# A change to a kernel

A Trainium2 kernel in Tile. Each change is traced through the code before it is run; then its result is given, and at the end why.

## The reference

~~~python
import numpy as np
def setup_inputs():
    m, k, n = 4096, 4096, 4096
    return {
        "a": np.random.randn(m, k).astype(np.float32),
        "b": np.random.randn(k, n).astype(np.float32),
        "alpha": np.float32(0.01),
    }
def reference(a: np.ndarray, b: np.ndarray, alpha: np.float32) -> np.ndarray:
    x = np.matmul(a, b)
    return np.where(x > 0, x, alpha * x)
import numpy as _np_drawn
_drawn = setup_inputs
def setup_inputs():
    _np_drawn.random.seed(242238721)
    return _drawn()
~~~

## The kernel

This version passes the check below. Parts that the changes do not touch are left out, as marked.

~~~python
from contextlib import ExitStack
import concourse.bass as bass
import concourse.tile as tile
from concourse import mybir
from concourse._compat import with_exitstack
from concourse.masks import make_identity
P = 128
DT = mybir.dt.float16
BF16 = mybir.dt.bfloat16
FP32 = mybir.dt.float32
U32 = mybir.dt.uint32
SQUARE = mybir.ActivationFunctionType.Square
I32 = mybir.dt.int32
ADD = mybir.AluOpType.add
SUB = mybir.AluOpType.subtract
MULT = mybir.AluOpType.mult
MAX = mybir.AluOpType.max
MIN = mybir.AluOpType.min
LE = mybir.AluOpType.is_le
GE = mybir.AluOpType.is_ge
X = mybir.AxisListType.X
XY = mybir.AxisListType.XY
KC = 8
KW = KC * P
KU = 4
RUNS = [2, 1]
NT = 512
MT = 4
RM = MT * P
TURNS = [[0], [0, 1], [1, 2, 3], [2, 3]]
CACHED = 2
LAST = 1
OTHERS = (0, 3)
KEPT_T = {CACHED: 1, 0: 2, 3: 2}
EVEN = 4.0
GREATEST = 1e7
LEAST = 1.0
@with_exitstack
def kernel_body(
    ctx: ExitStack,
    tc: tile.TileContext,
    a: bass.AP,
    b: bass.AP,
    alpha,
    out: bass.AP,
):
    nc = tc.nc
    M, K = a.shape
    K2, N = b.shape
    assert K == K2 == KU * KW
    alpha = float(alpha)
    G = M // (2 * RM)
    J = N // (2 * NT)
    small_pool = ctx.enter_context(tc.tile_pool(name="small", bufs=1))
    a_pool = ctx.enter_context(tc.tile_pool(name="ablk", bufs=2))
    x_pool = ctx.enter_context(tc.tile_pool(name="x", bufs=3))
    b_pool = ctx.enter_context(tc.tile_pool(name="bblk", bufs=2))
    a16_pool = ctx.enter_context(tc.tile_pool(name="a16", bufs=3))
    c_pool = ctx.enter_context(tc.tile_pool(name="c", bufs=2))
    dram_pool = ctx.enter_context(tc.tile_pool(name="kept", bufs=1, space=bass.MemoryType.DRAM))
    psum_pool = ctx.enter_context(tc.tile_pool(name="psum", bufs=1, space=bass.MemoryType.PSUM))
    ident = small_pool.tile([P, P], DT, name="ident")
    make_identity(nc, ident)
    ctx.enter_context(tc.manual_schedule())
    w = small_pool.tile([P, NT], DT, name="w")
    nc.vector.memset(w, 0.0)
    x = small_pool.tile([P, 8], FP32, name="x")
    nc.vector.memset(x, 0.0)
    b_two = [x_pool.tile([P, KC // 2, 2 * NT], FP32, name="b_in", tag="x") for _ in range(2)]
    b_in = [b_two[c // 4][:, c % 4, :] for c in range(KC)]
    a_in = x_pool.tile([P, MT, KW], FP32, name="a_in", tag="x")
    per = KC // RUNS[0]
    src = b[:per * P, :2 * NT].rearrange("(p c) n -> p c n", p=P)
    half = per * P // 2
    nc.sync.dma_start(a_in[:, 0, :half], a[:P, :half])
    nc.scalar.dma_start(a_in[:, 0, half:2 * half], a[:P, half:2 * half])
    nc.scalar.dma_start(b_in[0][:, :NT], src[:, 0, :NT])
    nc.sync.dma_start(b_in[0][:, NT:], src[:, 0, NT:])
    nc.scalar.activation(x, x, SQUARE)
    wp = psum_pool.tile([P, NT], FP32, name="wp", tag="ps3")
    for _ in range(11):
        nc.tensor.matmul(wp, w[:, :P], w, start=True, stop=True)
    at = {}
    bt = {}
    def new_a(g, h, u):
        if (g, h, u) not in at:
            tag = f"a{h + 1}{u // 2 + 1}"
            at[g, h, u] = a_pool.tile([P, KC // 2, RM, 2], DT, name=tag, tag=tag)
        return at[g, h, u]
    def new_b(j, u, nt):
        if (j, u, nt) not in bt:
            tag = f"b{u // 2 + 1}{nt + 1}"
            bt[j, u, nt] = b_pool.tile([P, KC, NT], DT, name=tag, tag=tag)
        return bt[j, u, nt]
    def load_a(row, k0, kw, tiles, to, dt=DT):
        kc = kw // P
        held = []
        def fetch():
            a16 = a16_pool.tile([P, 4 * tiles, kw // 4], dt, name="a16")
            for q in range(4):
                src = a[row:row + tiles * P, k0 + q * kw // 4:k0 + (q + 1) * kw // 4]
                nc.gpsimd.dma_start(a16[32 * q:32 * q + 32], src.rearrange("(g i) w -> i g w", i=32))
            held.append(a16)
        def turn(t0=0, t1=tiles):
            parts = to(t0, t1)
            n = kc // 2 // len(parts)
            src = (held[0][:, 4 * t0:4 * t1, :].rearrange("p g w -> p (g w)").bitcast(U32)
                   .rearrange("p (g j c) -> p g c j", j=32, c=kc // 2))
            for i, part in enumerate(parts):
                nc.vector.transpose(
                    part.rearrange("p c m e -> p c (m e)").bitcast(U32)
                    .rearrange("p c (g i) -> p g c i", i=32),
                    src[:, :, i * n:(i + 1) * n, :],
                )
        turn.held = held
        return fetch, turn
    def pieces_a(g, h, u, urgent=False):
        if u >= 2 or g:
            return [whole_half(g, h, mt, u // 2) for mt in range(MT) if u % 2 == 0]
        tiles = 2 * RUNS[u]
        kw = KW // RUNS[u]
        def piece(mt, tiles, r):
            def to(t0, t1):
                rows = slice((mt + t0) * P, (mt + t1) * P)
                return [new_a(g, h, u)[:, r * kw // P // 2:(r + 1) * kw // P // 2, rows, :]]
            row = ((g * 2 + h) * MT + mt) * P
            return load_a(row, u * KW + r * kw, kw, tiles, to)
# ... lines 128 to 131 left out
    def whole_half(g, h, mt, half):
        def to(t0, t1):
            rows = slice((mt + t0) * P, (mt + t1) * P)
            return [new_a(g, h, 2 * half + k)[:, :, rows, :] for k in range(2)]
        return load_a(((g * 2 + h) * MT + mt) * P, half * 2 * KW, 2 * KW, 1, to)
    def rows_of(mat, u, c, wide, whole):
        if u >= 2 or whole:
            per = 2 * KC
            k0 = u // 2 * 2 * KW
            c += u % 2 * KC
        else:
            per = KC // RUNS[u]
            k0 = u * KW + c // per * per * P
        return mat[k0:k0 + per * P, :].rearrange("(p c) n -> p c n", p=P)[:, c % per:c % per + wide, :]
    def b_rows(j, u, c, wide, nt=None, whole=False):
        n0 = j * 2 * NT + (nt or 0) * NT
        return rows_of(b[:, n0:n0 + (2 * NT if nt is None else NT)], u, c, wide, whole)
    def load_b(j, u, c, wide, nt):
        nc.gpsimd.dma_start(new_b(j, u, nt)[:, c:c + wide, :], b_rows(j, u, c, wide, nt))
    def place(g, h, mt, j, nt):
        row = ((g * 2 + h) * MT + mt) * P
        col = (j * 2 + nt) * NT
        return out[row:row + P, col:col + NT]
    def places(g, h, mt, j, nt):
        row = ((g * 2 + h) * MT + mt) * P
        col = (j * 2 + nt) * NT
        return out[row:row + 2 * P, col:col + NT].rearrange("(m p) n -> p m n", p=P)
    def plain(t):
        return t.rearrange("p c m e -> p (c m e)").rearrange("p (c m) -> p c m", c=KC)
    def a_cols(t, c, mt, is_plain=False):
        rows = slice(mt * P, (mt + 1) * P)
        return plain(t)[:, c, rows] if is_plain else t[:, c // 2, rows, c % 2]
    def new_bank(i):
        return psum_pool.tile([P, NT], FP32, name="ps", tag=f"ps{i}")
    stats = small_pool.tile([P, 3, 2, 16], FP32, name="stats")
# ... lines 167 to 169 left out
    class Measure:
        def __init__(self, which, parts, pairs, room=None):
            self.which, self.parts, self.pairs, self.room = which, parts, pairs, room
            self.held = []
        def place(self, n):
            if self.room is not None:
                return self.room[n] if isinstance(self.room, list) else self.room[:, n]
            return a16_pool.tile([P, 2048], BF16, name="sq", tag="a16")
        def square(self, n):
            to = self.place(n)
            nc.scalar.activation(to, self.parts[n], SQUARE)
            self.held.append(to)
        def begin(self):
            for n in range(3):
                self.square(n)
        def end(self):
            total, *more = self.held[:3]
            nc.vector.tensor_add(total, total, more[0])
            if len(self.held) == 3:
                self.square(3)
            nc.vector.tensor_add(total, total, more[1])
            nc.vector.tensor_add(total, total, self.held[3])
            fold(self.which, total, self.place(2), self.pairs)
    def fold(which, total, turned, pairs, weight=1.0):
        n = 1024
        nc.vector.tensor_add(total[:, :n], total[:, :n], total[:, n:2 * n])
        if not pairs:
            n = 512
            nc.vector.tensor_add(total[:, :n], total[:, :n], total[:, n:2 * n])
        nc.vector.transpose(turned[:, :n].bitcast(U32), total[:, :n].bitcast(U32))
        r = small_pool.tile([P, 16], FP32, name="r")
# ... lines 201 to 210 left out
    class MeasureFirst(Measure):
        def end(self):
            for pairs, n in ((False, 0), (True, 2)):
                if n:
                    self.square(3)
                total = self.held[n]
                nc.vector.tensor_add(total, total, self.held[n + 1])
                fold(self.which, total, self.held[n + 1], pairs, 2.0)
    def halves(t):
        t = t.rearrange("p x y -> p (x y)") if len(t.shape) == 3 else t.rearrange("p c m e -> p (c m e)")
        return [t[:, :2048], t[:, 2048:]]
    def mm(ps, h, u, mt, nt, c, first, last):
        nc.tensor.matmul(
            ps, a_cols(at[0, h, u], c, mt, (h, u) == (0, 0)), bt[0, u, nt][:, c, :],
            start=first, stop=last,
        )
# ... lines 227 to 235 left out
    for i, (_, h, u, _, _) in enumerate(steps):
        made = pieces_a(0, h, u, i == 1) if i else []
        more = []
        if u not in seen:
            more = [lambda u=u, c=c, nt=nt: load_b(0, u, c, 2, nt)
                    for c in range(0, KC, 2) for nt in range(2)]
# ... lines 242 to 249 left out
    def leaky(t):
        nc.vector.scalar_tensor_tensor(t, t, alpha, t, op0=MULT, op1=MAX if alpha <= 1 else MIN)
    def spill(t, h, mt, banks):
        for nt in range(2):
            kept = part[h][:, mt, nt * NT:(nt + 1) * NT]
            if t == 0:
                if nt:
                    nc.vector.tensor_copy(kept, banks[mt, nt])
                else:
                    nc.scalar.copy(kept, banks[mt, nt])
            else:
                nc.vector.tensor_add(kept, banks[mt, nt], kept)
    def leave_first(h, mt):
        kept = part[h][:, mt, :]
        leaky(kept)
        row = (h * MT + mt) * P
        if h == 0:
            nc.sync.dma_start(out[row:row + P, :2 * NT], kept)
        else:
            stores.append((out[row:row + P, :2 * NT], kept))
    runs = RUNS[0]
    rw = per * P
    a_rounded = a_pool.tile([P, MT, KW], DT, name="a_rounded", tag="a22")
# ... lines 273 to 275 left out
    for what, i, *more in order:
        if what == "a":
# ... lines 278 to 280 left out
            if (i, r) != (0, 0):
                nc.sync.dma_start(a_in[:, i:i + tiles, k], src)
        elif i:
            nc.sync.dma_start(b_in[i], b_rows(0, 0, i, 1)[:, 0, :])
    a0 = new_a(0, 0, 0)
    both = []
    def round_a(i, r, tiles):
        k = slice(r * rw, (r + 1) * rw)
        nc.vector.tensor_copy(a_rounded[:, i:i + tiles, k], a_in[:, i:i + tiles, k])
    def turn_a(i, r, tiles):
# ... lines 291 to 294 left out
        else:
            tag = "ps7" if r else f"ps{4 + i}"
            turned = psum_pool.tile([P, per, 2 if r else 1, P], DT, name="turned", tag=tag)
# ... lines 298 to 311 left out
    def round_b(i):
        for nt, copy in ((0, nc.scalar.copy), (1, nc.vector.tensor_copy)):
            copy(new_b(0, 0, nt)[:, i, :], b_in[i][:, nt * NT:(nt + 1) * NT])
    there = {"a": [], "b": []}
    waiting = []
    late = []
    banks = {}
    open_bank = {"late": False}
    def mm0(mt, c, nt, stop=False):
        if (mt, nt) == (MT - 1, 1) and not open_bank["late"]:
            late.append(c)
            return
        started = (mt, nt) in banks
        if not started:
            banks[mt, nt] = new_bank(2 * mt + nt)
        mm(banks[mt, nt], 0, 0, mt, nt, c, not started, stop)
    def work(keep=0):
        now = waiting[:len(waiting) - keep]
        del waiting[:len(now)]
        for nt in range(2):
            for mt, c in now:
                mm0(mt, c, nt)
    def ahead(n):
        return next(m for m in range(len(order) - n) if order[n + 1 + m][0] == "b")
# ... lines 336 to 358 left out
    room = x_pool.tile([P, 4, KC // 2 * RM], BF16, name="room", tag="x")
    part[0] = x_pool.tile([P, MT, 2 * NT], FP32, name="part", tag="x")
    for fetch in fetches[1]:
        fetch()
    for nt in range(2):
# ... lines 364 to 374 left out
    c_rooms = [c_pool.tile([P, 2048], BF16, name="sq", tag=f"c{n % 2}") for n in range(4)]
    first_columns = [
        Measure(1, halves(bt[0, 0, nt]) + halves(bt[0, 1, nt]), False, places)
        for nt, places in enumerate((room, c_rooms))]
    for i in range(1, len(steps)):
        t, h, u, first, last = steps[i]
        head = 0 if not new[i] else KC // 2 if last else KC
        groups = [([(mt, c) for c in range(head) for mt in range(MT)], None)]
        if i == 4:
# ... lines 384 to 398 left out
        if first:
            banks = {(mt, nt): new_bank(2 * mt + nt) for mt in range(MT) for nt in range(2)}
            if h not in part:
                part[h] = x_pool.tile([P, MT, 2 * NT], FP32, name="part", tag="x")
        for g, (todo, leaves) in enumerate(groups):
            for mt, c in todo:
                for nt in range(2):
                    mm(banks[mt, nt], h, u, mt, nt, c, first and c == 0, last and c == KC - 1)
            if i == 5 and g > 1:
                spill(t, h, leaves, banks)
            for piece, turn in enumerate(following):
                if where[piece] == g:
                    turn()
            if leaves is not None and (i != 5 or g == 1):
                spill(t, h, leaves, banks)
            if leaves is not None and t and i != 5:
                leave_first(h, leaves)
        if i == 3:
            for m in first_columns:
                m.begin()
        if i == 4:
            for m in first_columns:
                m.end()
        if i == 5:
            for mt in range(MT):
                leave_first(h, mt)
        if i == 5:
            first_measure = Measure(0, halves(at[0, 1, 0]) + halves(at[0, 1, 1]), True, room)
            first_measure.begin()
            last_columns = [
                Measure(1, halves(bt[0, 2, nt]) + halves(bt[0, 3, nt]), False, places)
                for nt, places in enumerate((room, c_rooms))]
            for n in range(4):
                last_columns[1].square(n)
        if i == 6:
            first_measure.end()
            for n in range(4):
                last_columns[0].square(n)
    last_columns[0].end()
    kept = dram_pool.tile([2, KU * KW, NT], DT, name="kept")
    kept_t = {(name, j): dram_pool.tile([2, P, KC * NT], DT, name=f"kept_{name}_{j}")
              for name in ("t3", "t2") for j in KEPT_T}
    kept_half = {j: dram_pool.tile([2, 2, P, KC * NT], DT, name=f"kept_half{j}") for j in (LAST, *OTHERS)}
    regions = [(0, j) for j in range(1, J)]
    regions += [(g, j) for g in range(1, G) for j in ([2, 0, 3, 1] if g < G - 1 else [2, 0, 1, 3])]
    def fetch_b(i, quads, ks):
        if i >= len(regions):
            return
        for half, nt in quads:
            for k in ks:
                fetch_unit(i, 2 * half + k, nt)
    def move_t(name, j, t, k, out, queue=nc.sync):
        ends = kept_t[name, j][k], t.rearrange("p c n -> p (c n)")
        queue.dma_start(*(ends if out else ends[::-1]))
    def fetch_unit(i, u, nt, later=False):
        g, j = regions[i]
        half = u // 2
        t = b_pool.tile([P, KC, NT], DT, name="b", tag=f"b{half + 1}{nt + 1}")
        have_b[i, u, nt] = t
        if later:
            nc.vector.memset(t[:, :1, :1], 0.0)
        if g > KEPT_T.get(j, G) and (half, nt) == (0, 1):
            move_t("t3", j, t, u, False)
        elif g and j == CACHED:
            nc.sync.dma_start(t, rows_of(kept[nt], u, 0, KC, True))
        elif half and (g and j == LAST or g > 1 and j in OTHERS):
            nc.sync.dma_start(t.rearrange("p c n -> p (c n)"), kept_half[j][u - 2, nt])
        else:
            for c in range(0, KC, 4):
                nc.gpsimd.dma_start(t[:, c:c + 4, :], b_rows(j, u, c, 4, nt, g > 0))
            if j == CACHED:
                wide = KC // (RUNS + [1, 1])[u]
                for c in range(0, KC, wide):
                    nc.sync.dma_start(rows_of(kept[nt], u, c, wide, False), t[:, c:c + wide, :])
    have_b = {(0, u, nt): bt[1, u, nt] for u in range(2) for nt in range(2)}
    s = {}
    whole_s = {}
    first_a = at[0, 0, 0]
    def flat(t):
        if t is first_a:
            return plain(t).rearrange("p (c e) m -> p c m e", e=2)
        return t.rearrange("p c m e -> p (c m e)")
    def like(t, other):
        return t if other is first_a else t.rearrange("p c m e -> p (c m e)")
    def a_sum(to, x0, x1, op):
        if x0 is first_a or x1 is first_a:
            f = lambda t: flat(t) if t is first_a else t
        else:
            f = flat
        nc.vector.tensor_tensor(f(to), f(x0), f(x1), op)
    def new_s(g, name):
        t = whole_s[g, name] = x_pool.tile([P, 2, KC // 2, RM, 2], DT, name=name, tag="x")
        for k in range(2):
            s[g, name, k] = t[:, k]
        return t
    def sum_a(g, name):
        blk = lambda h, half, k: at[g, h, 2 * half + k]
        if name != "s3" and (g, name, 0) not in s:
            new_s(g, name)
        for k in range(2):
            if name == "s1":
                a_sum(s[g, "s1", k], blk(1, 0, k), blk(1, 1, k), ADD)
            elif name == "s2":
                a_sum(s[g, "s2", k], s[g, "s1", k], blk(0, 0, k), SUB)
            elif name == "s3":
                s[g, "s3", k] = blk(1, 0, k)
                a_sum(s[g, "s3", k], blk(0, 0, k), blk(1, 0, k), SUB)
            else:
                a_sum(s[g, "s4", k], blk(0, 1, k), s[g, "s2", k], SUB)
    def operand(g, name, k):
        if name[0] == "s":
            return s[g, name, k]
        return at[g, int(name[1]) - 1, 2 * (int(name[2]) - 1) + k]
    def b_sum(to, x0, x1, op):
        f = lambda t: t.rearrange("p c n -> p (c n)")
        nc.vector.tensor_tensor(f(to), f(x0), f(x1), op)
    def measure(i, which, x, y):
        if which:
            tiles = [have_b[i, 2 * x + k, y] for k in ((1, 0) if regions[i][0] else (0, 1))]
        else:
            tiles = [at[regions[i][0], x, 2 * y + k] for k in range(2)]
        parts = halves(tiles[0]) + halves(tiles[1])
        if tiles[0] is first_a:
            return MeasureFirst(which, parts, None)
        return Measure(which, parts, not which)
    junk = small_pool.tile([P, NT], BF16, name="junk")
    rows_made = []
    def square_rows(piece, n, to):
        for q in range(4):
            nc.scalar.activation(junk, piece[:, q, :], SQUARE, accum_out=to[:, 4 * n + q:4 * n + q + 1])
    def note_rows(but=0):
        while len(rows_made) > but:
            r = rows_made.pop(0)
            for n, op in enumerate((MAX, MIN, ADD)):
                nc.vector.tensor_tensor(stats[:, n, 0], stats[:, n, 0], r, op)
    def judge(line):
        ends = small_pool.tile([P, 3, 2], FP32, name="ends")
        for n, op in enumerate((MAX, MIN, ADD)):
            nc.vector.tensor_reduce(ends[:, n], stats[:, n], axis=X, op=op)
        lines = dram_pool.tile([P, 6], FP32, name="lines")
        nc.sync.dma_start(lines, ends.rearrange("p n w -> p (n w)"))
        nc.sync.dma_start(line, lines.rearrange("p k -> (p k)").rearrange("(o k) -> o k", o=1))
        yield
        by = line.rearrange("o (p n w) -> o n w p", n=3, w=2)
        most, least, total, ok, more = (
            small_pool.tile([1, 2], FP32, name=name) for name in ("most", "least", "total", "ok", "more"))
        for t, n, op in ((most, 0, MAX), (least, 1, MIN), (total, 2, ADD)):
            nc.vector.tensor_reduce(t, by[:, n], axis=X, op=op)
        nc.vector.tensor_scalar(more, least, EVEN, None, op0=MULT)
        nc.vector.tensor_tensor(ok, most, more, LE)
        for t, limit, op in ((most, GREATEST, LE), (least, LEAST, GE), (total, 1e30, LE)):
            nc.vector.tensor_scalar(more, t, limit, None, op0=op)
            nc.vector.tensor_tensor(ok, ok, more, MULT)
        good = small_pool.tile([1, 1], I32, name="good")
        nc.vector.tensor_tensor(good, ok[:, :1], ok[:, 1:], MULT)
        yield good
    A11, A12, A22 = (0, 0, 0), (0, 0, 1), (0, 1, 1)
    B11, B12, B21, B22 = ((1, half, nt) for half in range(2) for nt in range(2))
    EARLY = {
        (1, 3): [B11], (1, 1): [B11], (2, 3): [B21], (2, 1): [B12], (3, 1): [B21],
    }
    MEASURED = {
# ... lines 561 to 563 left out
    PRODUCTS = [("a11", 0, 0), ("a12", 1, 0), ("s2", 0, 0), ("s3", 0, 1), ("s1", 0, 0), ("a22", 1, 0), ("s4", 1, 1)]
    HALF = NT // 2
    QUARTER = KC * HALF
    kept_s2 = dram_pool.tile([2, P, KC * RM], DT, name="kept_s2")
    kept_q = {name: dram_pool.tile([4, P, QUARTER], DT, name=f"kept_q{name}") for name in ("a22", "s4", "s1")}
    FIRST = {(2, 0), (2, 3), (3, 0), (3, 1), (3, 3)}
    kept_s3 = dram_pool.tile([P, QUARTER], DT, name="kept_s3")
    kept_x21 = {name: dram_pool.tile([P, QUARTER], DT, name=f"kept_x{name}") for name in ("a22", "s4")}
    side = 0
    def a_quarter(t):
        return t.rearrange("p (c m e) -> p c m e", m=HALF, e=2)
    def b_quarter(t):
        return t.rearrange("p (c n) -> p c n", n=HALF)
    def quarters_of_b(i, half, nt):
        return {(k, n): have_b[i, 2 * half + k, nt][:, :, n * HALF:(n + 1) * HALF]
                for k in range(2) for n in range(2)}
    def quarters_of_a(g, name):
        return {(h, k): operand(g, name, k)[:, :, h * HALF:(h + 1) * HALF, :] for h in range(2) for k in range(2)}
    def t3_of_b(y):
        nc.vector.tensor_tensor(y[0, 1], y[1, 1], y[0, 1], SUB)
    def sums_of_b(y, to, some=(2, 4, 1)):
        tt = nc.vector.tensor_tensor
        f = lambda n: b_quarter(to[n])
        if 2 in some:
            tt(f(2), y[0, 1], y[0, 0], ADD)
        if 4 in some:
            tt(f(4), y[1, 0], f(2), SUB)
        if 1 in some:
            tt(f(1), y[1, 1], f(2), SUB)
    def sums_of_a(g, name, room, some=(1, 2, 3, 4), made=None):
        x = {key: q.rearrange("p c m e -> p c (m e)") for key, q in quarters_of_a(g, name).items()}
        made = {} if made is None else made
        def make(n, x0, x1, op):
            if n not in some:
                return
            made[n] = room(n)
            f = lambda t: made[t].rearrange("p (c m) -> p c m", m=2 * HALF) if isinstance(t, int) else x[t]
            nc.vector.tensor_tensor(f(n), f(x0), f(x1), op)
            nc.sync.dma_start(kept_q[name][n - 1], made[n])
        make(1, (1, 0), (1, 1), ADD)
        make(2, 1, (0, 0), SUB)
        make(3, (0, 0), (1, 0), SUB)
        make(4, (0, 1), 2, SUB)
    def x21(g, name):
        return operand(g, name, 0)[:, :, HALF:, :]
    def by_chunk(t):
        return t.rearrange("p c m e -> p c (m e)") if len(t.shape) == 4 else t.rearrange("p (c m) -> p c m", m=2 * HALF)
    def keep_x21(g, name):
        if g < G - 1:
            nc.sync.dma_start(by_chunk(kept_x21[name]), by_chunk(x21(g, name)))
    def load_x21(g, name):
        if g:
            for c in range(KC // 2):
                nc.sync.dma_start(by_chunk(x21(g, name))[:, c], by_chunk(kept_x21[name])[:, c])
    def sums_of_s3(g, some, room=None):
        x = {key: by_chunk(q) for key, q in quarters_of_a(g, "s3").items()}
        rooms = s3_rooms(g)
        sx = {n: by_chunk(room) for n, room in rooms.items()}
        for n in some:
            if n == 4:
                sx[4] = by_chunk(room)
            x0, x1, op = {1: (x[1, 0], x[1, 1], ADD), 2: (sx[1], x[0, 0], SUB),
                          3: (x[0, 0], x[1, 0], SUB), 4: (x[0, 1], sx[2], SUB)}[n]
            nc.vector.tensor_tensor(sx[n], x0, x1, op)
            if n == 4:
                nc.sync.dma_start(kept_s3, room)
    def s3_rooms(g):
        return {1: x21(g, "a22"), 2: x21(g, "s4"), 3: x21(g, "s3")}
    def load_sums(name, to, which, queue=nc.sync):
        for n in which:
            queue.dma_start(to[n], kept_q[name][n - 1])
    def quarter_product(xq, yq, to, first=False, by_row=False, banks=1):
        order = [(c, m) for c in range(KC) for m in range(2)]
        if by_row:
            order = [(c, m) for m in range(2) for c in range(KC)]
        for c, m in order:
            rows = slice(m * P, (m + 1) * P)
            nc.tensor.matmul(
                to[m], xq[:, c // 2, rows, c % 2], yq[:, c, :],
                start=first and c == 0 and m < banks, stop=c == KC - 1, skip_group_check=True,
            )
    def into(bank):
        return [bank[:, m * HALF:(m + 1) * HALF] for m in range(2)]
    def pair(bank):
        return bank.rearrange("p (m n) -> p m n", m=2)
    def new_a16(_=None):
        return a16_pool.tile([P, QUARTER], DT, name="q16", tag="a16")
    def load_s2(g, k, later=False):
        t = s[g, "s2", k]
        if later:
            nc.vector.memset(t[:, 0, :1, :1], 0.0)
        nc.sync.dma_start(t.rearrange("p c m e -> p (c m e)"), kept_s2[k])
    def keep_s2(g):
        for k in range(2):
            nc.sync.dma_start(kept_s2[k], s[g, "s2", k].rearrange("p c m e -> p (c m e)"))
    def next_a(g, h, half):
        made = [p for k in range(2) for p in pieces_a(g, h, 2 * half + k)]
        return made
    in_quarters = False
    Y, Z = [4, 5, 6, 7], [0, 1, 2, 3]
    for i, (g, j) in enumerate(regions):
        ks = (1, 0) if in_quarters else (0, 1)
        late_s2 = in_quarters
        final = i == len(regions) - 1
        turning = i + 1 < len(regions) and regions[i + 1][0] != g
        B = lambda half, nt, k: have_b[i, 2 * half + k, nt]
        in_first = (g, j) in FIRST
        if in_first:
            shared_bank = Z[1]
            Y, Z = [Z[2], Z[3], Y[0], Z[0]], [Y[1], Y[2], Z[1], Y[3]]
        else:
            Y, Z = Z, Y
        def keep_half(some=(0, 1)):
            for nt in some:
                for k in ks:
                    nc.sync.dma_start(kept_half[j][k, nt], B(1, nt, k).rearrange("p c n -> p (c n)"))
        def product(n, banks, first):
            name, half, nt = PRODUCTS[n]
            if in_first:
                for k in ks:
                    for q in (0, 1, 3, 2):
                        for c in range(KC):
                            for m, to in enumerate(into(banks[q])):
                                nc.tensor.matmul(
                                    to, a_cols(operand(g, name, k), c, q // 2 * 2 + m),
                                    B(half, nt, k)[:, c, q % 2 * HALF:(q % 2 + 1) * HALF],
                                    start=False, stop=(k, c) == (ks[-1], KC - 1), skip_group_check=True,
                                )
                return
            ks_here = (0, 1) if n == 0 and second_of_group else ks
            todo = [(k, c) for k in ks_here for c in range(KC)]
            order = [(mt, k, c) for k, c in todo for mt in range(MT)]
            if n == 0 or n == 2 and in_fourth:
                order[-16:] = [(mt, k, c) for mt in range(MT) for k, c in todo[-4:]]
            elif n == 1:
                order[:16] = [(mt, k, c) for mt in range(MT) for k, c in todo[:4]]
            if n == 0 and late_s2:
                order = [(mt, k, c) for k in ks_here for mts in ((0, 1), (2, 3)) for c in range(KC) for mt in mts]
            for mt, k, c in order:
                t = operand(g, name, k)
                nc.tensor.matmul(
                    banks[mt], a_cols(t, c, mt, t is first_a), B(half, nt, k)[:, c, :],
                    start=first and (k, c) == todo[0], stop=(k, c) == todo[-1], skip_group_check=not first,
                )
        def new_c(side):
            pairs = [c_pool.tile([P, 2, NT], FP32, name="c", tag=f"c{side}") for _ in range(2)]
            return pairs, [pairs[mt // 2][:, mt % 2, :] for mt in range(MT)]
        def onto(y, r, n):
            if in_first:
                return into(y[2 * r + n])
            return [y[2 * r + m][:, n * HALF:(n + 1) * HALF] for m in range(2)]
        def pieces(pairs, banks):
            if in_first:
                return [(pairs[q // 2][:, :, q % 2 * HALF:(q % 2 + 1) * HALF], pair(banks[q])) for q in range(4)]
            return [(pairs[mt // 2][:, mt % 2, :], banks[mt]) for mt in range(MT)]
        def keep(banks, side):
            pairs, kept = new_c(side)
            for to, bank in pieces(pairs, banks):
                nc.scalar.copy(to, bank)
            return pairs, kept
        def add_pieces(pairs, banks):
            for to, bank in pieces(pairs, banks):
                nc.vector.tensor_add(to, bank, to)
        def fourth_in_quarters(banks, tq, sx):
            pairs, kept = new_c(side)
            b = quarters_of_b(i, 0, 1)
            x = quarters_of_a(g, "s3")
            one, other, third, fourth = banks
            t = lambda n: b_quarter(tq[n])
            block = lambda r, n: pairs[r][:, :, n * HALF:(n + 1) * HALF]
            quarter_product(x[0, 1], b[1, 0], into(fourth), True)
            quarter_product(x[0, 0], b[0, 0], into(one), True)
            nc.scalar.copy(block(0, 0), pair(one))
            quarter_product(x[1, 1], t(4), into(third), True)
            nc.scalar.copy(block(1, 0), pair(third))
            quarter_product(sx[2], t(2), into(one))
            nc.scalar.copy(block(0, 1), pair(one))
# ... lines 741 to 778 left out
            def copied(r, n, bank):
                room = pairs[r][:, :, n * HALF:(n + 1) * HALF]
                nc.scalar.copy(room, pair(bank))
                return room
            def more(r, n, room):
                if in_first:
                    nc.vector.tensor_add(pair(y[2 * r + n]), pair(y[2 * r + n]), room)
                    return
                for m, to in enumerate(onto_y(r, n)):
                    nc.vector.tensor_add(to, to, room[:, m])
# ... lines 789 to 813 left out
        def sixth_in_quarters(pairs, banks, v_pairs, v, y, tq, sq):
# ... lines 815 to 821 left out
            def more(r, n, t):
                block = pairs[r][:, :, n * HALF:(n + 1) * HALF]
                nc.vector.tensor_add(block, pair(t), block)
            def following(n, room=None):
                next_s[n] = new_a16() if room is None else room
                load_sums("s4", next_s, (n,), nc.scalar)
# ... lines 828 to 842 left out
            next_t[4] = tq[2]
            if not final:
                sums_of_b(y7, next_t, (4,))
            quarter_product(sx(3), b[0, 1], into(chain))
            nc.scalar.copy(one, chain)
            more(1, 1, chain)
            following(1, sq.get("last"))
            quarter_product(sx(4), b[1, 1], into(other))
            more(0, 1, other)
            following(3, sq.get("room"))
            quarter_product(x[1, 1], t(4), into(one))
            more(1, 0, one)
# ... lines 855 to 884 left out
        def nothing():
            while True:
                yield
# ... lines 888 to 948 left out
            def more(mt, n, bank):
                nc.vector.tensor_add(part(kept[mt], n), bank, part(kept[mt], n))
# ... lines 951 to 980 left out
        def add(acc, banks):
            for to, bank in zip(acc, banks):
                nc.vector.tensor_add(to, bank, to)
        def add_v():
            for to, more in zip(u2_pairs, v_pairs):
                f = lambda t: t.rearrange("p m n -> p (m n)")
                nc.vector.tensor_add(f(to), f(to), f(more))
        def leave(pairs, h, nt, some=(0, 1)):
            for r, t in enumerate(pairs):
                if r not in some:
                    continue
                leaky(t.rearrange("p m n -> p (m n)"))
                nc.sync.dma_start(places(g, h, 2 * r, j, nt), t)
        if i == 0:
            for u, nt in ((2, 0), (2, 1), (3, 0), (3, 1)):
# ... lines 996 to 1005 left out
        def fetch_a(h, half, n):
            if n == 0:
                coming["rows", h, half] = small_pool.tile([P, 16], FP32, name="rows", tag=f"rows{half}")
            coming[h, half][n][0]()
        def square_a(h, half, n):
            square_rows(coming[h, half][n][1].held[0], n, coming["rows", h, half])
            if n == MT - 1:
                rows_made.append(coming["rows", h, half])
        def turn_a_in(h, half, n):
            coming[h, half][n][1]()
            square_a(h, half, n)
        def bring_a(h, half, some=range(MT)):
            if turning:
                for n in some:
                    fetch_a(h, half, n)
                    turn_a_in(h, half, n)
        y = [new_bank(Y[mt]) for mt in range(MT)]
        z = [None if in_first and mt == 2 else new_bank(Z[mt]) for mt in range(MT)]
        middle, late_ones, fifth, sixth = MEASURED.get((g, j), (None, [], None, None))
        middle = middle and measure(i, *middle)
        late_ones = [measure(i, *x) for x in late_ones]
        first_of_group = i == 0 or regions[i - 1][0] != g
        in_quarters = g > 0 and not turning
        in_fourth = in_quarters and not first_of_group
        next_first = not final and regions[i + 1] in FIRST
        second_of_group = in_fourth and regions[i - 2][0] != g
        early = [measure(i, *block) for block in EARLY.get((g, j), [])]
        have_t2 = g > KEPT_T.get(j, G)
        at_once, afterwards = ([], early) if in_first or have_t2 else (early[:1], early[1:])
        for m in at_once:
            m.begin()
        if first_of_group and g:
            keep_s2(g)
        if in_first:
            shared = new_bank(shared_bank)
            first_in_quarters(y, shared, z, first_t, first_s)
            new_s(g, "s2")
            load_s2(g, ks[0])
        else:
            product(0, y, True)
        if second_of_group:
            sums_of_s3(g, (2,))
        for m in at_once:
            m.end()
        if not in_first:
            for mt in range(MT):
                nc.scalar.copy(z[mt], y[mt])
        if second_of_group:
            sums_of_a(g, "s1", new_a16)
        if have_t2:
            for k in ks:
                t = have_b[i, k, 0] = b_pool.tile([P, KC, NT], DT, name="b", tag="b11")
                move_t("t2", j, t, k, False, nc.scalar)
        for m in afterwards:
            m.begin()
            if have_t2:
                m.end()
        if middle:
            middle.begin()
        for k in ks:
            if have_t2:
                if late_s2:
                    load_s2(g, ks[1], True)
                break
            b_sum(B(0, 1, k), B(1, 1, k), B(0, 1, k), SUB)
            if late_s2 and k == ks[0]:
                load_s2(g, ks[1], True)
            b_sum(B(0, 0, k), B(0, 1, k), B(0, 0, k), ADD)
            if g == KEPT_T.get(j):
                move_t("t3", j, B(0, 1, k), k, True)
                move_t("t2", j, B(0, 0, k), k, True)
        if middle:
            middle.end()
        if i == 0:
            last_columns[1].end()
        for m in [] if have_t2 else afterwards:
            m.end()
        if final:
            judged = judge(a16_pool.tile([1, P * 6], FP32, name="line", tag="a16"))
            next(judged)
        if g == 1 and j in OTHERS or (g, j) == (0, LAST):
            keep_half((0,))
        note_rows()
        if first_of_group:
            sum_a(g, "s3")
            if g:
                sum_a(g, "s4")
        bring_a(0, 0, range(1 if g else 4))
        product(1, z, False)
        if turning and g:
            b_sum(B(1, 0, ks[0]), B(1, 0, ks[0]), B(0, 0, ks[0]), SUB)
            t3_of_b(quarters_of_b(i, 0, 1))
            bring_a(0, 0, [1, 2])
        u1_pairs, _ = keep(z, side)
        if in_fourth:
            s5 = {n: new_a16() for n in (4, 2, 1)}
            load_sums("s1", s5, (4, 2, 1))
        leave(u1_pairs, 0, 0)
        if g:
            bring_a(0, 0, [3])
        if in_fourth:
            b_sum(B(1, 0, ks[0]), B(1, 0, ks[0]), B(0, 0, ks[0]), SUB)
        if final:
            good = next(judged)
        if (g, j) == (0, LAST):
            keep_half((1,))
        for k in [] if in_fourth else ks[1:] if turning and g else ks:
            b_sum(B(1, 0, k), B(1, 0, k), B(0, 0, k), SUB)
        if turning and g:
            for n in range(3):
                fetch_a(0, 1, n)
        if first_of_group and g:
            keep_x21(g, "s4")
            sums_of_a(g, "s4", new_a16)
        if not g:
            bring_a(0, 1)
        product(2, y, False)
        if late_ones:
            late_ones[0].begin()
        u2_pairs, u2 = keep(y, 1 - side)
        if g:
            t = x_pool.tile([P, 4, QUARTER], DT, name="q", tag="x")
        if in_fourth:
            s5[3] = t[:, 3]
            load_sums("s1", s5, (3,))
            if g == 1 and j in OTHERS:
                keep_half((1,))
        if turning and g:
            tq, sx4 = {2: t[:, 0], 4: t[:, 1], 1: t[:, 2]}, t[:, 3]
            sums_of_b(quarters_of_b(i, 0, 1), tq, (2, 4, 1))
            nc.sync.dma_start(sx4, kept_s3)
        if in_fourth:
            b_sum(B(0, 0, ks[0]), B(1, 1, ks[0]), B(0, 0, ks[0]), SUB)
            y7 = quarters_of_b(i, 0, 1)
            column_halves = [slice(n * HALF, (n + 1) * HALF) for n in range(2)]
            less_t2 = [(B(1, 0, ks[1])[:, :, n], B(1, 0, ks[1])[:, :, n], B(0, 0, ks[1])[:, :, n]) for n in column_halves]
            into_t1 = [(B(0, 0, ks[1])[:, :, n], B(1, 1, ks[1])[:, :, n], B(0, 0, ks[1])[:, :, n]) for n in column_halves]
            for some in less_t2, into_t1:
                for x in some:
                    nc.vector.tensor_tensor(*x, SUB)
                if g > 1 and some is less_t2:
                    t3_of_b(y7)
        else:
            for k in ks:
                b_sum(B(0, 0, k), B(1, 1, k), B(0, 0, k), SUB)
        if i == 0:
            sum_a(g, "s4")
        if late_ones:
            late_ones[0].end()
        if in_quarters and first_of_group:
            sq = {4: t[:, 3]}
            sums_of_a(g, "a22", lambda n: sq.setdefault(n, sq[4] if n == 4 else new_a16()))
            sq["room"] = t[:, 3]
            keep_x21(g, "a22")
        z = [new_bank(Z[mt]) for mt in range(MT)]
        def s3_fourth(room):
            if second_of_group:
                sums_of_s3(g, (4,), room)
            else:
                nc.sync.dma_start(room, kept_s3)
        if in_fourth:
            y6 = quarters_of_b(i, 1, 0)
            t5 = {2: t[:, 0], 1: t[:, 1], 4: t[:, 2]}
            y5 = quarters_of_b(i, 0, 0)
            t3_of_b(y5)
            sums_of_b(y5, t5)
            if g == 1:
                t3_of_b(y7)
            tq, sq = {}, {}
            def for_the_fourth():
                tq[2] = new_a16()
                sums_of_b(y7, tq, (2,))
                yield
                tq[1] = new_a16()
                sums_of_b(y7, tq, (1,))
                s3_fourth(t[:, 0])
                yield
                sq[1] = new_a16()
                load_sums("a22", sq, (1,))
                tq[4] = t[:, 2]
                sums_of_b(y7, tq, (4,))
                yield
            v_pairs, v = new_c(side)
            fifth_in_quarters(y, z, t5, s5, v_pairs, for_the_fourth())
            z = [new_bank(Z[n]) for n in (2, 3, 1, 0)]
            t6 = {2: t[:, 1], 1: t[:, 3], 4: t[:, 2]}
            late = t[:, 0]
            fetch_b(i + 1, [(0, 0)], (1, 0))
# ... lines 1194 to 1201 left out
            sums_of_b(y6, tq, (4,))
        elif turning and g:
            v_pairs, v, parts = fourth_in_quarters(z, tq, {**s3_rooms(g), 4: a_quarter(sx4)})
            if turning:
                for n in range(3):
                    turn_a_in(0, 1, n)
            for n, (to, bank) in enumerate(parts):
                nc.vector.tensor_add(to, bank, to)
            if turning:
                add_v()
            if turning:
                z = [new_bank(Z[mt]) for mt in range(MT)]
                for mt in range(MT):
                    nc.scalar.copy(z[mt], u2[mt])
        else:
            product(3, z, True)
            v_pairs, v = keep(z, side)
        if in_quarters and first_of_group:
            tq = {2: t[:, 0], 1: t[:, 1], 4: t[:, 2]}
        fetch_b(i + 1, [(0, 1)], (1, 0) if in_fourth else (0, 1) if turning and g else ks)
        if turning:
            new_s(g + 1, "s2")
            if g:
                bring_a(0, 1, [3])
            note_rows(1)
            for n in range(3):
                fetch_a(1, 0, n)
            turn_a_in(1, 0, 0)
            fetch_a(1, 0, 3)
            load_x21(g, "a22")
            load_x21(g, "s4")
        for m in late_ones[1:]:
            m.begin()
            m.end()
        if in_quarters and first_of_group:
            t3_of_b(quarters_of_b(i, 1, 0))
            sums_of_b(quarters_of_b(i, 1, 0), tq)
            t3_of_b(quarters_of_b(i, 1, 1))
            add_v()
        if not in_fourth:
            product(4, y, False)
        if turning:
            new_s(g + 1, "s1")
        if in_quarters:
            banks = [new_bank(Z[n]) for n in range(MT)]
            tq, sq = sixth_in_quarters(u2_pairs, banks, v_pairs, v, y, tq, sq)
        else:
            add(v, y)
            leave(v_pairs, 1, 1)
        if turning:
            for n in range(1, MT):
                turn_a_in(1, 0, n)
            note_rows(1)
        if fifth:
            fifth = measure(i + 1, *fifth)
            fifth.begin()
            fifth.end()
        if not in_fourth:
            fetch_b(i + 1, [(0, 0)], ks)
        if not in_quarters:
            product(5, z, False)
            if g:
                for mt in range(MT):
                    nc.scalar.copy(u2[mt], z[mt])
            else:
                add(u2[::-1], z[::-1])
        if turning:
            bring_a(1, 1, range(3))
            for k in range(2):
                fetch_unit(i + 1, 2 + k, 0, True)
        else:
            fetch_b(i + 1, [(1, 0)], (1, 0) if in_quarters else ks)
        leave(u2_pairs, 1, 0)
        if sixth:
            sixth = measure(i + sixth[0], *sixth)
            sixth.begin()
            sixth.end()
        if turning:
            note_rows()
            fetch_a(1, 1, 3)
            coming[1, 1][3][1]()
            for name in ("s1", "s2"):
                sum_a(g + 1, name)
        if in_quarters:
            if first_of_group:
                sums_of_s3(g, (1, 3))
            rest = y, new_bank(Z[3]), new_bank(Z[2]), tq, sq
            if final:
                even, last = seventh_at_the_end(*rest, new_bank(Z[1]), new_bank(Z[0]))
            else:
                first_t, first_s = {}, {}
                between = for_the_first(tq, sq, first_t, first_s) if next_first else nothing()
                kept_c = seventh_in_quarters(*rest, between)
                fetch_b(i + 1, [(1, 1)], (1, 0))
                if not next_first:
                    new_s(g, "s2")
                    load_s2(g, 1)
                leave(kept_c, 0, 1)
        else:
            product(6, y, False)
            fetch_b(i + 1, [(1, 1)], ks)
            kept_c, _ = keep(y, side)
            if turning:
                square_a(1, 1, 3)
            leave(kept_c, 0, 1)
        side = 1 - side
    back = dram_pool.tile([MT, P, NT], FP32, name="back")
    about_to_leave = 2 * regions[-1][0], 2 * regions[-1][1] + 1
    with tc.If(even == 0):
        for m in range(M // RM):
            a_blocks = []
            for u in range(KU):
                t = a_pool.tile([P, KC // 2, RM, 2], BF16, name="a", tag=f"a{u // 2 + 1}{m % 2 + 1}")
                for mt in range(0, MT, 2):
                    to = lambda t0, t1: [t[:, :, (mt + t0) * P:(mt + t1) * P, :]]
                    fetch, turn = load_a((m * MT + mt) * P, u * KW, KW, 2, to, BF16)
                    fetch()
                    turn()
                a_blocks.append(t)
            for n in range(N // NT):
                banks = [new_bank(n % 2 * 4 + mt) for mt in range(MT)]
                cols = slice(n * NT, (n + 1) * NT)
                for u in range(KU):
                    t = b_pool.tile([P, KC, NT], BF16, name="b", tag=f"b{u // 2 + 1}{n % 2 + 1}")
                    src = b[u * KW:(u + 1) * KW, cols].rearrange("(p c) n -> p c n", p=P)
                    nc.gpsimd.dma_start(t, src)
                    for c in range(KC):
                        for mt in range(MT):
# ... lines 1330 to 1333 left out
                for mt in range(MT):
                    t = c_pool.tile([P, 2, NT], FP32, name="c", tag=f"c{side}")[:, 0]
                    nc.scalar.copy(t, banks[mt])
                    leaky(t)
                    if (m, n) == about_to_leave:
                        nc.sync.dma_start(back[mt], t)
                        nc.gpsimd.dma_start(last[mt][1], back[mt])
                    else:
                        nc.sync.dma_start(out[(m * MT + mt) * P:(m * MT + mt + 1) * P, cols], t)
    for to, t in last:
        nc.sync.dma_start(to, t)
_INS = ['a', 'b', 'alpha']
_OUTS = [((4096, 4096), 'float32')]
_NUMBERS = {'alpha': 0.009999999776482582}
def kernel(**inputs):
# ... lines 1349 to 1352 left out
    from concourse.bass_utils import run_bass_kernel_spmd as _run
    nc = _bacc.Bacc("TRN2", target_bir_lowering=False, num_devices=1)
    arrays, args = {}, []
    for name in _INS:
# ... lines 1357 to 1363 left out
        args.append(nc.dram_tensor(f"in_{name}_dram", a.shape, _mybir.dt.from_np(a.dtype), kind="ExternalInput").ap())
    for i, (shape, dtype) in enumerate(_OUTS):
        dt = _mybir.dt.from_np(_np.dtype(dtype))
        args.append(nc.dram_tensor(f"out_{i}_dram", shape, dt, kind="ExternalOutput").ap())
# ... lines 1368 to 1373 left out
~~~

## The check

Each version is built for the chip and then run in the instruction-level simulator with its race detector on. The run must end, and the outputs must be finite and agree with the reference within bounds. A version can fail by a data race, a semaphore race, a deadlock, NaN or inf, wrong values, a read of memory that it has not written, or a refusal by the build. The simulator fills memory that was never written with NaN and refuses most reads of bytes that still belong to an earlier tile. Tile gives a tile its slot at its first write; tiles of one tag take their slots in the order in which the code first writes them, while other ready work may be reordered; a deadlock over slots is found when the kernel is built.

## Change 1, to the kernel above

~~~diff
--- before.py
+++ after.py
@@ -32,6 +32,7 @@
 LAST = 1
 OTHERS = (0, 3)
 KEPT_T = {CACHED: 1, 0: 2, 3: 2}
+KEPT_IN = {(LAST, 0): 0, (LAST, 1): 0, (0, 0): 0, (0, 1): 1, (3, 0): 1, (3, 1): 1}
 EVEN = 4.0
 GREATEST = 1e7
 LEAST = 1.0
@@ -461,7 +462,7 @@
             move_t("t3", j, t, u, False)
         elif g and j == CACHED:
             nc.sync.dma_start(t, rows_of(kept[nt], u, 0, KC, True))
-        elif half and (g and j == LAST or g > 1 and j in OTHERS):
+        elif half and g > KEPT_IN.get((j, nt), G):
             nc.sync.dma_start(t.rearrange("p c n -> p (c n)"), kept_half[j][u - 2, nt])
         else:
             for c in range(0, KC, 4):
@@ -673,10 +674,12 @@
             Y, Z = [Z[2], Z[3], Y[0], Z[0]], [Y[1], Y[2], Z[1], Y[3]]
         else:
             Y, Z = Z, Y
-        def keep_half(some=(0, 1)):
-            for nt in some:
-                for k in ks:
-                    nc.sync.dma_start(kept_half[j][k, nt], B(1, nt, k).rearrange("p c n -> p (c n)"))
+        def keep_half(nt, behind=False):
+            for k in ks if KEPT_IN.get((j, nt)) == g else ():
+                t = B(1, nt, k).rearrange("p c n -> p (c n)")
+                if behind:
+                    nc.vector.tensor_copy(t[:, :1], t[:, :1])
+                nc.sync.dma_start(kept_half[j][k, nt], t)
         def product(n, banks, first):
             name, half, nt = PRODUCTS[n]
             if in_first:
@@ -1083,8 +1086,10 @@
         if final:
             judged = judge(a16_pool.tile([1, P * 6], FP32, name="line", tag="a16"))
             next(judged)
-        if g == 1 and j in OTHERS or (g, j) == (0, LAST):
-            keep_half((0,))
+        keep_half(0)
+        if i == 0:
+            for k in ks:
+                nc.sync.dma_start(kept_half[0][k, 0], bt[0, 2 + k, 0].rearrange("p c n -> p (c n)"))
         note_rows()
         if first_of_group:
             sum_a(g, "s3")
@@ -1107,8 +1112,8 @@
             b_sum(B(1, 0, ks[0]), B(1, 0, ks[0]), B(0, 0, ks[0]), SUB)
         if final:
             good = next(judged)
-        if (g, j) == (0, LAST):
-            keep_half((1,))
+        if i == 0:
+            keep_half(1)
         for k in [] if in_fourth else ks[1:] if turning and g else ks:
             b_sum(B(1, 0, k), B(1, 0, k), B(0, 0, k), SUB)
         if turning and g:
@@ -1128,8 +1133,7 @@
         if in_fourth:
             s5[3] = t[:, 3]
             load_sums("s1", s5, (3,))
-            if g == 1 and j in OTHERS:
-                keep_half((1,))
+            keep_half(1)
         if turning and g:
             tq, sx4 = {2: t[:, 0], 4: t[:, 1], 1: t[:, 2]}, t[:, 3]
             sums_of_b(quarters_of_b(i, 0, 1), tq, (2, 4, 1))
@@ -1265,6 +1269,8 @@
                     nc.scalar.copy(u2[mt], z[mt])
             else:
                 add(u2[::-1], z[::-1])
+        if not g and i:
+            keep_half(1)
         if turning:
             bring_a(1, 1, range(3))
             for k in range(2):
~~~

### Trace

1. The diff, hunk by hunk.
   - `KEPT_IN` is a new table from (j, nt) to the group g in which half 1 of b is stored.
   - `fetch_unit` selects the `kept_half` read by `g > KEPT_IN.get((j, nt), G)`.
   - `keep_half(nt, behind=False)` stores one nt, only where the table names the present g. With `behind` it would also add a VectorE copy onto itself.
   - After the judge block, `keep_half(0)` runs in every region. At i == 0 two sync DMAs also store `bt[0, 2 + k, 0]` into `kept_half[0][k, 0]`; these tiles have tag `b21`.
   - Before the B21 subtraction, the `(0, LAST)` condition becomes i == 0.
   - In the `in_fourth` block, `keep_half(1)` loses its guard.
   - After product 5, a new `keep_half(1)` runs under `not g and i`.

2. Regions. G = 4096 // 1024 = 4 and J = 4. The list is (0,1), (0,2), (0,3), then (1,2), (1,0), (1,3), (1,1), then the same four for g = 2, then (3,2), (3,0), (3,1), (3,3). That makes 15 regions, i = 0..14.

3. Does every kept read have a writer? For j = 1, both nt have table value 0. At i = 0, `keep_half(0)` and `keep_half(1)` write all four blocks, and reads begin at g = 1. For (3, 0) and (3, 1) the value is 1; region (1,3) is `in_fourth`, so both calls write, and reads begin at g = 2. For (0, 1) the value is 1; region (1,0) is `in_fourth`, so its `keep_half(1)` writes. (0, 0) has value 0, is read first for region (1,0), and its only writer is the new i == 0 loop. j = 2 falls to the CACHED branch for g > 0; at g = 0 the default 4 gives false. Coverage closes on the printed calls.

4. Does the late `keep_half(1)` store anything changed? At i = 1 the key (2, 1) is absent. At i = 2 the key (3, 1) gives 1, not 0. It issues nothing, and `behind` is never true. In region (1,0), the printed sums before the `in_fourth` call write B(0,1), B(1,0) and B(0,0), and only read B(1,1). Closed.

5. Are the bytes of the new store the right ones? `bt[0, 2, 0]` and `bt[0, 3, 0]` hold column block j = 0, nt = 0. `rows_of` with u >= 2 takes the 16-row-per-partition arrangement, which is also the one used with `whole` true. The destination block is [P, KC * NT] = [128, 4096] fp16, matching `p (c n)`. The prologue's printed uses afterwards are matmul reads and squares into `room`. Layout and contents match.

6. Are those tiles still alive at the new DMA? `new_b` gives u = 2 and u = 3 at nt = 0 the tag `b{u // 2 + 1}{nt + 1}` = `b21`. `b_pool` has `bufs=2`, so the two tiles fill both slots. Before the change their last printed reads are the matmuls and `last_columns[0].square(n)`, all ahead of the region loop. Now the last accessor of each is the new sync DMA inside region 0.

7. Which tiles follow them in `b21`? `have_b` starts with `bt[1, u, nt]` for u in range(2) only. Region 0 needs `have_b[0, 2, 0]` and `have_b[0, 3, 0]`, since `keep_half(0)` evaluates `B(1, 0, k)` at once. The header `for u, nt in ((2, 0), (2, 1), (3, 0), (3, 1)):` stands under `if i == 0`, before product 0. Its body is partly left out. Both printed makers of such tiles, `fetch_unit` and `new_b`, give tag `b21` here. Whatever the exact lines, the two region tiles must be written before `keep_half(0)` reads them, and they need the two slots of step 6.

8. The waits, k = 0 then k = 1, with slots S0 (old u = 2) and S1 (old u = 3):
   - F0 writes the new u = 2 tile into S0 and needs the old tile released, so it needs new DMA N0, which reads `bt[0, 2, 0]`.
   - F1 writes the new u = 3 tile into S1 and needs N1.
   - K0, the sync DMA `kept_half[1][0, 0]` from `B(1, 0, 0)`, needs F0. K1 needs F1.
   - The code gives the sync queue K0, K1, N0, N1.

   Hence F0 waits for N0, N0 stands behind K0 on the same queue, and K0 waits for F0. The cycle is F0 → N0 → K0 → F0, and k = 1 closes in the same manner.

9. Can another free slot break it? There are two slots, both held by the old tiles until N0 and N1, so there is none. Can the sync queue be reordered to put N0 before K0? The kernel is under `tc.manual_schedule()`, entered just after the identity is made, which points to the written order. If the builder moved the ready N0 forward, the cycle would vanish; no printed line asks for that.

10. Would it instead be a read of overwritten bytes? That needs the old tile to be released before its last accessor. The release depends on all accessors, N0 among them, so F0 is held back and does not overwrite S0 early. The symptom is a wait, not a stale read.

11. Remaining places. The new DRAM stores go to `kept_half[0]`, already allocated for `OTHERS`, so no space is added. The read for region (1,0) is ordered by the tile dependency on `kept_half[0]`. Removing the old g = 1 store of (0, 0) takes no needed write away, because the new i == 0 loop writes that block.

12. Weighing. Steps 3 to 5 find table, layout and coverage sound. The fault is the lifetime extension in steps 6 to 8: both old `b21` tiles are read after their successors are loaded and after sync stores that need those successors. This is met in region 0 when slots are assigned. The forecast is a slot deadlock found at the build; the remaining doubt is whether the scheduler may hoist the two ready DMAs.

Verdict before the run: it deadlocks (chance of passing: 13 in 100).

### Result

The version deadlocked.

~~~text
DeadlockException: Deadlock detected!
Tile b_1022 (needed by I-1023, InstDMACopy from kernel.py::469) is waiting for a slot of tag 'b21' of pool 'bblk' (bufs=2); all of that tag's slots are held by b21_500, b21_603.
If the tiles on a line above must be live at the same time, raise bufs= for their tag or give some of them another tag.
  line 1374, in kernel: with _tile.TileContext(nc) as tc:
~~~

## Trying a fix

Steps 6 to 8 found it: `b_1022`, written by I-1023 at line 469, waits for tag `b21` (bufs=2), held by `b21_500` and `b21_603`, whose last readers are the added stores. Those stores must not stand on the sync queue behind stores that need the successors' loads, so they move ahead of the region loop.

~~~diff
--- before.py
+++ after.py
@@ -441,4 +441,6 @@
               for name in ("t3", "t2") for j in KEPT_T}
     kept_half = {j: dram_pool.tile([2, 2, P, KC * NT], DT, name=f"kept_half{j}") for j in (LAST, *OTHERS)}
+    for k in range(2):
+        nc.sync.dma_start(kept_half[0][k, 0], bt[0, 2 + k, 0].rearrange("p c n -> p (c n)"))
     regions = [(0, j) for j in range(1, J)]
     regions += [(g, j) for g in range(1, G) for j in ([2, 0, 3, 1] if g < G - 1 else [2, 0, 1, 3])]
@@ -1088,7 +1090,4 @@
             next(judged)
         keep_half(0)
-        if i == 0:
-            for k in ks:
-                nc.sync.dma_start(kept_half[0][k, 0], bt[0, 2 + k, 0].rearrange("p c n -> p (c n)"))
         note_rows()
         if first_of_group:
~~~

The stores now need only the prologue's loads, and both old `b21` tiles can be released before `fetch_unit` needs their slots; no sync DMA that needs a successor stands ahead of them. The same bytes reach `kept_half[0]`, and no tile or space is added. The remaining risk is a second fault hidden behind the build's refusal, such as a race on the kept blocks, or a wait made by a left-out line. Printed reads and writers match, so a pass is likely. Chance of passing: 88 in 100.

The patched version passed the check.

The pass confirms that both old `b21` tiles can be released once their stores stand before the region loop; the patched version was not run on a chip. The patch cures the fault and keeps the table and the first-group store of `(0, 0)`. Region 0's `b21` loads still wait for those stores, as the shared slots require. No printed line shows another place to mend. Neither `behind` nor the `not g and i` call issues anything.

## Why change 1 failed

The rule is that a tile's slot is freed only after all its accessors, so under `manual_schedule`, where no other slot of the tag can come free, none of them may stand, in its engine's written order, behind an instruction that needs the load waiting for the slot. It comes from Tile's releases and from slots given at first write. Before the change the printed reads of both old tiles ended ahead of the region loop, and column block 0 was stored at g = 1 from that region's own tile.

On a chip. The build stops while the instructions are being ordered, so no program exists and nothing reaches a chip.

The trace in hindsight. Steps 6 to 8 decided it: two old tiles, two slots, and a new last reader placed behind the successor's load. Recounted: 15 regions; 16 rows per partition; [128, 4096] blocks. Step 7 rested partly on the left-out body of the `(2, 0), (2, 1), (3, 0), (3, 1)` loop; the message supports it by naming the DMA in `fetch_unit` and tag `b21`. The doubt left in steps 9 and 12, whether the ready stores could be hoisted, is settled: they were not, and the patched version, which writes them earlier, builds. The K0 link on the sync queue in step 8 is not shown by the message.

To carry over. When a change adds a late read of a tile from an earlier phase, go through the tiles of the same tag first written before that read. At each of those first writes, count the earlier tiles of the tag that still have an access to come. Under `manual_schedule`, the build stops where that count has reached `bufs` and every one of those tiles has an access that stands, in its engine's written order, behind an instruction that needs the new tile.
